# A change to a kernel

A Trainium2 kernel in Tile. Each change is traced through the code before it is run; then its result is given, and at the end why.

## The inputs

From the reference program:

~~~python
D_MODEL = 1024
BATCH = 1
SEQ = 256
DEPTH = 2
EPS = 1e-6
ROPE_THETA = 10000.0
NEG_INF = -1e30
D_FF = 2816
N_BRANCH = 3
MIX_WIDTH = 512
MLA_HEADS = 8
MLA_Q_RANK = 256
MLA_KV_RANK = 128
MLA_NOPE = 64
MLA_ROPE = 32
MLA_V = 64
MLA_QK = MLA_NOPE + MLA_ROPE
ATTN_BLOCK_Q = 128
GDN_HEADS = 4
GDN_DK = 128
GDN_DV = 128
GDN_CONV = 4
GDN_CHUNK = 64
MOBA_HEADS = 8
MOBA_DH = 64
MOBA_BLOCK = 256
MOBA_TOPK = 3
MOBA_QCHUNK = 64
IN_SPLITS = (
    MLA_Q_RANK,
    MLA_KV_RANK,
    MLA_ROPE,
    GDN_HEADS * GDN_DK,
    GDN_HEADS * GDN_DK,
    GDN_HEADS * GDN_DV,
    GDN_HEADS,
    GDN_HEADS,
    GDN_HEADS * GDN_DV,
    3 * MOBA_HEADS * MOBA_DH,
    N_BRANCH * D_MODEL,
)
D_IN = sum(IN_SPLITS)
SC_GROUPS = 8
SC_WIDTH = 512
SC_WIDTH_CONV = 3
CF_GROUPS = 8
CF_WIDTH = 512
CF_WIDTH_CONV = 31
EV_IN = 3 * SC_WIDTH + 2 * CF_WIDTH
EV_OUT_IN = SC_WIDTH + CF_WIDTH
LRU_HEADS = 8
LRU_WIDTH = 512
LRU_BLOCK = LRU_WIDTH // LRU_HEADS
LRU_CONV = 4
LRU_C = 8.0
def setup_inputs(seed=0):
    out = dict(first_inputs(seed))
    for name, value in second_inputs(seed + 1).items():
        if name != "x":
            out[name + "_2"] = value
    return out
def setup_inputs(seed=0):
    import zlib
    import numpy as np
    out = dict(_drawn_inputs(seed))
    spreads = {}
    factors = {'ffa_norm': 2.938,
     'mla_cq_norm': 8.0,
     'mla_ckv_norm': 8.0,
     'mla_q_norm': 8.0,
     'mla_k_norm': 8.0,
     'gdn_out_norm': 4.845,
     'moba_q_norm': 8.0,
     'moba_k_norm': 8.0,
     'ffb_norm': 3.761,
     'ev_cf_conv_b_2': 20.542,
     'ev_cf_ln_g_2': 21.388,
     'ev_cf_ln_b_2': 64.0,
     'od_lru_conv_b_2': 200.0,
     'od_lru_ba_2': 200.0,
     'od_lru_bx_2': 200.0,
     'od_q_norm_g_2': 143.672,
     'od_k_norm_g_2': 154.743,
     'ffn_conv_b_2': 64.0,
     'mix_norm_g_2': 2.86,
     'ffn_norm_g_2': 8.0,
     'od_lru_wa_2': 47.504,
     'od_lru_wx_2': 29.104,
     'od_lru_lam_2': 48.304,
     'od_lru_conv_w_2': 8.0}
    for name, (base, spread) in spreads.items():
        noise = np.random.default_rng([zlib.crc32(name.encode()), seed]).standard_normal(out[name].shape)
        drawn = base * np.exp(spread * noise) if base else spread * noise
        out[name] = jnp.asarray(drawn.astype(out[name].dtype))
    for name, factor in factors.items():
        out[name] = (out[name] * factor).astype(out[name].dtype)
    return out
~~~

## The kernel

This version passes the check below. Parts that the changes do not touch are left out, as marked.

~~~python
from contextlib import ExitStack
import numpy as np
import concourse.bass as bass
import concourse.tile as tile
from concourse import mybir
from concourse._compat import with_exitstack
F32 = mybir.dt.float32
F32R = mybir.dt.float32r
I32 = mybir.dt.int32
AF = mybir.ActivationFunctionType
OP = mybir.AluOpType
AX = mybir.AxisListType.X
S, D, DFF = 256, 1024, 2816
KD, KF = D // 128, DFF // 128
EPS = 1e-6
NEG = -1e30
MAGIC = float(0x5F3759DF)
DILS = ((128, 1), (512, 4), (2048, 16))
# ... lines 19 to 25 stand in the diff
    return [[(c, c + 256)] for c in starts]
_FF_IN = _mixed(*(o + c * 256 for c in range(11) for o in (0, DFF)))
_OUT = _runs((0, D))
def _rows(chunks, *kts):
    cuts = [(sum(kts[:i]), k) for i, k in enumerate(kts)]
    return [(c, cut) for c in chunks for cut in cuts]
STREAMS = {
    "ffa_w_in": _rows(_FF_IN, 8),
    "ffa_w_out": _rows(_OUT, *DOWN_KT),
    "w_in": _rows([[(0, 416), (1952, 1960)]] + [[(c, c + 512)] for c in range(2472, 4008, 512)], 4, 4)
            + _rows(_runs((416, 1952), (1960, 2472), (4008, 7080)), 8),
    "mla_w_uq": _rows([[(0, 768)]], 2),
    "mla_w_ukv": _rows([[(0, 1024)]], 1),
    "w_branch": [([(c, c + 512)], (4 * n, 4)) for n in range(3) for c in (0, 512)],
    "w_out": _rows(_OUT, 8),
    "ffb_w_in": _rows(_FF_IN, 8),
    "ffb_w_out": _rows(_OUT, *DOWN_KT),
    "ev_w_in_2": _rows(_runs((0, 2560)), 8),
    "ev_w_out_2": [(c, (k, 4)) for k in (0, 4) for c in _OUT],
    "od_w_in_2": _rows(_runs((0, 1024)), 8)
                 + [x for c in range(1024, 3328, 768)
                    for x in _rows([[(c, c + 512)]], 4, 4) + _rows(_runs((c + 512, c + 768)), 8)],
    "od_w_out_2": [(c, (k, n)) for k, n in ((0, 4), (4, 2)) for c in _OUT],
    "ffn_w_gate_2": _rows(_runs((0, DFF)), 8),
    "ffn_w_up_2": _rows(_runs((0, DFF)), 8),
    "ffn_w_down_2": _rows(_OUT, *DOWN_KT),
}
W_MOBA, W_GDN, W_Z, W_GATES = 2, 8, 14, 16
def _pack(w, chunks):
    layers, n = w.shape[0], w.shape[-1]
    w = w.reshape(layers, -1, 128, n)
    parts = []
    for l in range(layers):
        for pieces, (k0, kk) in chunks:
            v = np.concatenate([w[l, k0:k0 + kk, :, a:b] for a, b in pieces], axis=2)
            parts.append(v.transpose(1, 0, 2).reshape(-1))
    return np.concatenate(parts)
def _lay_out_params(inp):
    cols = []
    def chan(a):
        a = np.asarray(a).reshape(-1, 128)
        cols.append(a.T)
    def taps(a):
        k, c = a.shape
        cols.append(a.reshape(k, c // 128, 128).transpose(2, 1, 0).reshape(128, -1))
    def row(a):
        cols.append(np.broadcast_to(np.asarray(a).reshape(1, -1), (128, np.asarray(a).size)))
    def pad(a):
        c = np.zeros((128, 1), np.float32)
        c[:a.size, 0] = a
        cols.append(c)
    at = {}
    def put(name, f, a):
        at[name] = sum(c.shape[1] for c in cols)
        f(a)
    put("ffa_norm0", chan, inp["ffa_norm"][0])
    put("first", chan, inp["ffa_norm"][1])
    at["ffa_norm1"] = at["first"]
    for l in range(2):
        for nm in ("mix_norm", "ffb_norm", "mla_cq_norm", "mla_ckv_norm"):
            put(f"{nm}{l}", chan, inp[nm][l])
        for nm in ("mla_q_norm", "mla_k_norm"):
            put(f"{nm}{l}", pad, inp[nm][l])
            put(f"{nm}_rope{l}", row, inp[nm][l][64:96])
        for nm in ("moba_q_norm", "moba_k_norm", "gdn_a_log", "gdn_dt_bias"):
            put(f"{nm}{l}", row, inp[nm][l])
        put(f"gdn_conv{l}", taps, inp["gdn_conv"][l])
# ... lines 93 to 99 left out
    swapped = np.asarray(inp["ev_cf_conv_w_2"][0])[TAPS_HERE:TAPS_PE]
# ... lines 101 to 112 left out
def _constants():
# ... lines 114 to 116 left out
    def put(name, a):
        at[name] = sum(c.shape[1] for c in cols)
        cols.append(np.asarray(a, f).reshape(128, -1))
# ... lines 120 to 143 left out
def _all(gen):
    while True:
        try:
            next(gen)
        except StopIteration as e:
            return e.value
def _mix(main, fill, ratio):
    due = 0.0
    while True:
# ... lines 153 to 157 left out
        while due >= 1:
            due -= 1
            next(fill, None)
def _weave(*gens):
    gens = list(gens)
    while gens:
# ... lines 164 to 170 left out
def _chain(*gens):
    for g in gens:
        for _ in g:
            yield
class _Net:
# ... lines 176 to 180 left out
        ps = bass.MemoryType.PSUM
# ... lines 182 to 197 left out
    def ps(self, name="pm"):
# ... lines 199 to 201 left out
    def chunk(self, name, i, between=None):
        nc = self.nc
        if (name, i) in self.early:
            return self.early.pop((name, i))
        chunks = [(kt, sum(b - a for a, b in cols)) for cols, (_, kt) in STREAMS[name]]
# ... lines 207 to 216 left out
        step = WPIECE // cols
        for k0 in range(0, kt, step):
            kk = min(step, kt - k0)
            m = kk * cols
            if between is not None:
                between(k0)
                nc.sync.dma_start(out=st[:, k0 * cols:k0 * cols + m], in_=src(k0 * cols, m))
            s = st[:, k0 * cols:k0 * cols + m]
            hi = self.whl.tile([128, WPIECE], F32R, tag="whi", name="whi")
            lo = self.whl.tile([128, WPIECE], F32R, tag="wlo", name="wlo")
            self.hi = nc.scalar.activation(hi[:, :m], s, AF.Copy).ins
            nc.vector.tensor_tensor(lo[:, :m], s, hi[:, :m].bitcast(F32), op=OP.subtract)
            v = lambda t: t[:, :m].rearrange("p (k c) -> p k c", k=kk)
            pieces.append((k0, kk, v(hi), v(lo)))
        return pieces
    def lazy(self, name, i):
        nc = self.nc
        chunks = [(kt, sum(b - a for a, b in cols)) for cols, (_, kt) in STREAMS[name]]
        off = sum(128 * kt * cols for kt, cols in chunks[:i])
        kt, cols = chunks[i]
        step = WPIECE // cols
        got = []
        def load():
            got.append(self.wst.tile([128, WMAX], F32, tag="st", name="st"))
            nc.sync.dma_start(out=got[0][:, :kt * cols], in_=bass.AP(
                tensor=self.w[name].tensor, offset=off, ap=[[kt * cols, 128], [1, kt * cols]]))
        def part(k0):
            def high():
                kk = min(step, kt - k0)
                m = kk * cols
                src = got[0][:, k0 * cols:k0 * cols + m]
                hi = self.whl.tile([128, WPIECE], F32R, tag="whi", name="whi")
                lo = self.whl.tile([128, WPIECE], F32R, tag="wlo", name="wlo")
                nc.scalar.activation(hi[:, :m], src, AF.Copy)
                v = lambda t: t[:, :m].rearrange("p (k c) -> p k c", k=kk)
                def low():
                    nc.vector.tensor_tensor(lo[:, :m], src, hi[:, :m].bitcast(F32), op=OP.subtract)
                return (k0, kk, v(hi), v(lo)), low
            return high
        return load, [part(k0) for k0 in range(0, kt, step)]
# ... lines 257 to 261 left out
    def train(self, calls):
        last = None
        for out, a, b, kw in calls:
            if last is None:
                last = self.nc.tensor.matmul(out, a, b, **kw).ins
            else:
                with self.tc.issue_after(last):
                    last = self.nc.tensor.matmul(out, a, b, **kw).ins
    def split(self, hi, lo, src, scale=None):
        nc = self.nc
        if scale is None:
            nc.scalar.activation(hi, src, AF.Copy)
            nc.vector.tensor_tensor(lo, src, hi.bitcast(F32), op=OP.subtract)
        else:
            nc.scalar.activation(hi, src, AF.Copy, scale=scale)
            nc.vector.scalar_tensor_tensor(lo, src, scale, hi.bitcast(F32), op0=OP.mult, op1=OP.subtract)
    def rsqrt(self, v, n, name="rs"):
# ... lines 279 to 284 left out
        for _ in range(3):
# ... lines 286 to 305 left out
    def rows(self, cols, name):
# ... lines 307 to 333 left out
    def stats(self, row=True):
# ... lines 335 to 344 left out
        if row:
            self.R = self.rows(self.rc, "R")
    def xs(self, k):
        return self.xh[:, k, :], self.xl[:, k, :]
    def gather_T(self, p, xs, pieces, first, last, col=0, blocks=2):
        for k0, kk, hi, lo in pieces:
            for b in range(blocks):
                c = slice(col + b * 128, col + (b + 1) * 128)
                for k in range(kk):
                    self.mm3(p[:, b * S:(b + 1) * S], (hi[:, k, c], lo[:, k, c]), xs(k0 + k),
                             first == k0 + k and b == 0, last == k0 + k, skip_group_check=True)
                yield
    def gather_pair(self, ps, xx, pieces, first, last):
        mm = self.nc.tensor.matmul
        for k0, kk, hi, lo in pieces:
            for b, p in enumerate(ps):
                c = slice(b * 128, (b + 1) * 128)
                for k in range(kk):
                    x = xx[:, k0 + k - first]
                    mm(p, hi[:, k, c], x.rearrange("p e s -> p (e s)"), start=first == k0 + k, stop=False,
                       skip_group_check=True)
                    mm(p[:, S:], lo[:, k, c], x[:, 0, :], start=False, stop=last == k0 + k, skip_group_check=True)
    def proj_pair(self, name, i, get, nm):
        ps = [get(nm) for _ in range(2)]
        self.gather_pair(ps, self.xx, self.chunk(name, i), 0, KD - 1)
        return ps
    def gather_nat(self, p, xs, pieces, first, last, cols):
        for k0, kk, hi, lo in pieces:
            for t in range(2):
                for k in range(kk):
                    x = [a[:, t * 128:(t + 1) * 128] for a in xs(k0 + k)]
                    self.mm3(p[:, t * cols:(t + 1) * cols], x, (hi[:, k, :], lo[:, k, :]),
                             first == k0 + k and t == 0, last == k0 + k, skip_group_check=True)
                yield
    def proj_T(self, name, i, nm="pp"):
        p = self.pa(nm)
        yield from self.gather_T(p, self.xs, self.chunk(name, i), 0, KD - 1)
        return p
    def proj_nat(self, name, i, cols, nm="pn"):
        p = self.pa(nm)
        yield from self.gather_nat(p, self.xs, self.chunk(name, i), 0, KD - 1, cols)
        return p
    def wide_nat(self, name, i, cols, nm="pn"):
        ps = [self.pa(nm) for _ in range(2)]
        for j in range(2):
            for k0, kk, hi, lo in self.chunk(name, i + j):
                for t in range(2):
                    for k in range(kk):
                        m = 4 * j + k0 + k
                        x = [a[:, t * 128:(t + 1) * 128] for a in self.xs(m)]
                        self.mm3(ps[t][:, :cols], x, (hi[:, k, :], lo[:, k, :]), m == 0, m == KD - 1)
# ... lines 396 to 399 left out
    def residual(self, gain, name, layer, kts, xs, scale=None):
# ... lines 401 to 403 left out
        for c in range(4):
            pair = not callable(xs) and c < 3
            p = [self.pa("pr") for _ in range(2)] if pair else self.pa("pr")
            k0 = 0
            for j, kk in enumerate(kts):
                pieces = self.chunk(name, (layer * 4 + c) * len(kts) + j)
                if pair:
                    self.gather_pair(p, xs, pieces, -k0, sum(kts) - 1 - k0)
                else:
                    parts = xs if callable(xs) else lambda k: (xs[:, k, 0, :], xs[:, k, 1, :])
                    _all(self.gather_T(p, lambda k: parts(k0 + k), pieces, -k0, sum(kts) - 1 - k0))
                k0 += kk
# ... lines 416 to 439 left out
    def start(self, gain, weights):
# ... lines 441 to 446 left out
        first = self.pat["first"]
        dma(out=self.P[:, :first], in_=self.params[:, :first])
# ... lines 449 to 451 left out
        first_hi = self.hi
        self.early[weights[1]] = self.chunk(*weights[1])
        dma(out=self.C, in_=self.consts[:, :self.cat["dil0"]])
        dma(out=self.P[:, first:], in_=self.params[:, first:])
# ... lines 456 to 461 left out
    def ffn(self, gate, up, down, layer, scale, gain, conv=None):
        nc = self.nc
        v2 = lambda a: a.rearrange("p (b s) -> p b s", b=2)
        with ExitStack() as ctx:
            big = ctx.enter_context(self.tc.tile_pool(name="ffg", bufs=1))
            wk = ctx.enter_context(self.tc.tile_pool(name="ffw", bufs=2))
# ... lines 468 to 476 left out
            for c in range(11):
# ... lines 478 to 480 left out
                else:
                    pg = _all(self.proj_T(*gate(c), "pg"))
                if c == 0:
                    pu = _all(self.proj_T(*up(c), "pu"))
# ... lines 485 to 515 left out
    def attend_p(self, at, T, sc, nsc):
        nc = self.nc
        L = [self.ps("pL") for _ in T]
# ... lines 519 to 523 left out
        for e in range(2):
# ... lines 525 to 540 left out
            prs.append(pr)
        return prs
    def attend_o(self, at, prs, vs, po):
        nc = self.nc
        PT = []
        for pr in prs:
# ... lines 547 to 549 left out
            PT.append(at.tile([128, 384], F32, tag="PT", bufs=2, name="PT"))
# ... lines 551 to 580 left out
    def rope(self, at, x, heads, d, tabs, t):
# ... lines 582 to 584 left out
        m1, m2 = (self.work(at, heads * d).rearrange("p (h d) -> p h d", h=heads) for _ in range(2))
# ... lines 586 to 589 left out
    def rope_tables(self, pool, gain, d, name):
        out = []
        for nm in ("cos", "sin"):
# ... lines 593 to 595 left out
            out.append(t)
        return out
    def mixer(self, l, gain):
        pool = lambda ctx, name, bufs, **kw: ctx.enter_context(
            self.tc.tile_pool(name=name, bufs=bufs, reuse_waits="tile", **kw))
        with ExitStack() as ctx:
# ... lines 602 to 606 left out
            with ExitStack() as c2:
# ... lines 608 to 621 left out
                with ExitStack() as c3:
# ... lines 623 to 630 left out
                    _all(m)
# ... lines 632 to 643 left out
                _all(f2)
            with ExitStack() as c2:
# ... lines 646 to 651 left out
                us = tiles("us")
# ... lines 653 to 660 left out
                with self.tc.manual_schedule(engines={mybir.EngineType.PE}):
                    with ExitStack() as c3:
# ... lines 663 to 665 left out
                        _all(side)
                        _mix(self.gdn_solve(out, us, M), rest, 1.65)
                    cr.close()
                    with ExitStack() as c3:
                        brs[1] = _mix(self.gdn_scan(big, pool(c3, "mxj", 2), scal, out, us, got["sz"], vq), rest, 1.5)
                    _all(rest)
            with ExitStack() as c2:
# ... lines 673 to 675 left out
                _all(self.merge(l, big, mg, 1, got["gate1"], brs[1], (mh, ml)))
                self.residual(gain, "w_out", l, (8,), lambda k: (mh[:, k, :], ml[:, k, :]))
    def gates(self, l, big, out, n, c):
# ... lines 679 to 685 left out
        out.append(th)
    def merge(self, l, big, mg, n, gate, br, last=None):
        nc = self.nc
        for c in range(2):
            pieces = self.chunk("w_branch", 6 * l + 2 * n + c)
            ps = [self.pa("pb") for _ in range(2)]
            for piece in pieces:
                for b in range(2):
                    _all(self.gather_T(ps[b], lambda k: (br[0][:, k, :], br[1][:, k, :]), [piece], 0, 3, col=256 * b))
                    yield
            for b in range(2):
# ... lines 697 to 704 left out
                (nc.gpsimd if last is None else nc.vector).tensor_tensor(v, v, g, op=OP.add)
                if last is not None:
                    self.split(last[0][:, m:m + 2, :], last[1][:, m:m + 2, :], v, 0.5)
    def branch_out(self, big):
        return [big.tile([128, 4, S], F32R, tag=f"br{e}", bufs=2, name=f"br{e}") for e in "hl"]
    def mla_c(self, l, big):
        nc = self.nc
        csb = big.tile([128, 2, 424], F32, name="csb")
        ps = _all(self.wide_nat("w_in", 28 * l, 424, "pc"))
# ... lines 714 to 719 left out
    def mla_qkv(self, l, at, tmp, csb, q, kn, kv):
# ... lines 721 to 731 left out
        for _ in range(3):
# ... lines 733 to 752 left out
        ps = [[self.ps("pq") for h in range(2)] for t in range(2)]
        for k0, kk, hi, lo in self.chunk("mla_w_uq", l):
            for t in range(2):
                for h in range(2):
                    c = slice(h * 384, (h + 1) * 384)
                    self.mm3(ps[t][h][:, :384], cs(k0, t), (hi[:, 0, c], lo[:, 0, c]), k0 == 0, k0 == 1)
# ... lines 759 to 860 left out
    def gdn_gates(self, l, gp, csb):
# ... lines 862 to 876 left out
        for _ in range(2):
# ... lines 878 to 930 left out
    def gdn_keys(self, gk, at, raw, Dn, beta):
# ... lines 932 to 935 left out
        for t in range(2):
            p = self.transposes("pgk", lambda h: raw[:, h, t * 128:(t + 1) * 128])
            kr.append(gk.tile([128, 512], F32, name=f"kr{t}"))
# ... lines 939 to 950 left out
        for t in range(2):
            p = self.ps("pA")
            self.inner(p, raw, raw, t)
            A.append(gk.tile([128, 256], F32, name=f"A{t}"))
# ... lines 955 to 972 left out
    def gdn_rest(self, out, wk, raw, scal, Dt, kr, rs, vq):
# ... lines 974 to 998 left out
        for t in range(2):
# ... lines 1000 to 1002 left out
            qd.append(wk.tile([128, 512], F32, name=f"qd{t}"))
# ... lines 1004 to 1066 left out
    def gdn_solve(self, out, us, M):
# ... lines 1068 to 1070 left out
        for t in range(2):
            pw = [self.ps("pw") for _ in range(2)]
# ... lines 1073 to 1084 left out
            nc.scalar.activation(us[t], p, AF.Copy)
            yield
    def gdn_scan(self, big, wk, scal, out, us, sz, vq):
# ... lines 1088 to 1113 left out
        for c in range(4):
# ... lines 1115 to 1119 left out
            if c > 0:
# ... lines 1121 to 1124 left out
                nc.vector.tensor_tensor(vn[wr, :], us[t][wr, :], po[wr, :], op=OP.subtract)
                yield
            else:
                vn = us[t]
# ... lines 1129 to 1141 left out
                cc = slice(h * 128, (h + 1) * 128)
                mm(po[orow, cc], qkT[t][wr, h * 64:h * 64 + 64], vn[wr, cc],
                   start=(c == 0 and h == 0), stop=True, skip_group_check=True)
            nc.scalar.activation(on[orow, :], po[orow, :], AF.Copy)
            yield
            if c == 1:
                ons = [norm(0, on)]
            if c == 2:
                yield
                finish(0, ons[0])
        r = norm(1, on)
        for _ in range(4):
            yield
        finish(1, r)
        yield
        return oh, ol
    def gdn_z(self, l, big, wk):
        nc = self.nc
        sz = big.tile([128, 4, S], F32, name="sz")
        g = self.par(f"gdn_out_norm{l}", 1)
        for c in range(2):
            p = yield from self.proj_T("w_in", 28 * l + W_Z + c, "pz")
            v = sz[:, 2 * c:2 * c + 2, :]
            nc.vector.tensor_tensor(v, p.rearrange("p (b s) -> p b s", b=2), self.Rb(), op=OP.mult)
            th = wk.tile([128, 2, S], F32, tag="gth", name="zt")
            nc.scalar.activation(th, v, AF.Tanh, scale=0.5)
            nc.vector.scalar_tensor_tensor(v, th, 1.0, v, op0=OP.add, op1=OP.mult)
            nc.vector.tensor_scalar(v, v, g, 0.5, op0=OP.mult, op1=OP.mult)
        return sz
    def diagonals(self, pool):
        nc = self.nc
        n, here, there = 4 * TAPS, TAPS_HERE, TAPS_PE - TAPS_HERE
        self.cw = pool.tile([128, n], F32, name="cw")
        nc.scalar.activation(self.cw, self.par("cf_conv", n), AF.Copy, scale=0.5)
        cs = pool.tile([128, 4 * there], F32, name="cws")
        nc.scalar.activation(cs, self.par("cf_swap", 4 * there), AF.Copy, scale=0.5)
        eye = pool.tile([128, 64], F32, name="eye2")
        half = lambda c: slice(64 * c, 64 * c + 64)
        for c in range(2):
            nc.gpsimd.tensor_copy(eye[half(c), :], self.ident[half(c), half(c)])
        self.dg = pool.tile([128, 4, TAPS_PE, 64], F32, name="dg")
        for b in range(4):
            for k0, m, w in ((0, here, self.cw[:, TAPS * b:TAPS * b + here]), (here, there, cs[:, there * b:there * (b + 1)])):
                nc.gpsimd.tensor_tensor(self.dg[:, b, k0:k0 + m, :], eye.unsqueeze(1).to_broadcast([128, m, 64]),
                                        w.unsqueeze(2).to_broadcast([128, m, 64]), op=OP.mult)
    def even(self, gain):
        nc = self.nc
        v2 = lambda a: a.rearrange("p (b s) -> p b s", b=2)
        half = lambda c: slice(64 * c, 64 * c + 64)
        ET = mybir.EngineType
        with ExitStack() as ctx:
            big = ctx.enter_context(self.tc.tile_pool(name="evb", bufs=1))
            wk = ctx.enter_context(self.tc.tile_pool(name="evw", bufs=2))
            ctx.enter_context(self.tc.manual_schedule(engines={ET.PE, ET.DVE, ET.Activation}))
            yh = big.tile([128, 8, S], F32R, name="yh")
            yl = big.tile([128, 8, S], F32R, name="yl")
            ys = lambda k: (yh[:, k, :], yl[:, k, :])
            u, us = (big.tile([128, 4, S + TAPS - 1], F32, name=n) for n in ("u", "us"))
            nc.gpsimd.memset(u[:, :, 0:TAPS - 1], 0.0)
            cv = big.tile([128, 4, S], F32, name="cv")
            sq = big.tile([128, 4, S], F32, name="sq")
            RR = big.tile([128, S], F32, name="RR")
            hn = big.tile([128, 8], F32, name="hn")
            CW = lambda b, k: self.cw[:, TAPS * b + k:TAPS * b + k + 1]
            T2 = lambda n: wk.tile([128, 2, S], F32, tag=n, name=n)
            tt, stt = nc.vector.tensor_tensor, nc.vector.scalar_tensor_tensor
# ... lines 1208 to 1213 stand in the diff
                    cost, part = todo.pop(0)
                    spent[0] -= cost
                    part()
                if not todo:
                    spent[0] = 0.0
            names = [("ev_w_in_2", i) for i in (6, 8, 7, 9, 2, 4, 0, 3, 5, 1)] + [("ev_w_out_2", i) for i in range(8)]
            stream = []
            for name, i in names:
                load, parts = self.lazy(name, i)
                stream += [(load if k == 0 else None, part) for k, part in enumerate(parts)]
            ready = []
            at = [0]
            def high():
                if at[0] < len(stream):
                    load, part = stream[at[0]]
                    at[0] += 1
                    if load:
                        load()
                    piece, low = part()
# ... lines 1233 to 1240 stand in the diff
            def proj(nm):
                p = got[nm] = self.pa("p" + nm[0])
                return [lambda: step(p, self.xs, 0, KD - 1)] * 2
            def row():
                self.R = self.rows(self.rc, "R")
            def gate(c):
                def z():
                    got["z"] = T2("z")
                    tt(got["z"], v2(got[f"g{c}"]), self.Rb(), op=OP.mult)
                    nc.scalar.activation(got["z"], got["z"], AF.Tanh, scale=0.5)
                def a():
                    got["ua"] = T2("ua")
                    tt(got["ua"], v2(got[f"a{c}"]), self.Rb(), op=OP.mult)
                def out():
                    b = slice(2 * c, 2 * c + 2)
                    stt(u[:, b, TAPS - 1:], got["z"], 1.0, got["ua"], op0=OP.add, op1=OP.mult)
                    for e in range(2):
                        nc.scalar.dma_start(out=us[half(e), b, :], in_=u[half(1 - e), b, :])
                    for m in (2 * c, 2 * c + 1):
                        nc.scalar.activation(cv[:, m, :], u[:, m, TAPS - 1:], AF.Identity, scale=CW(m, TAPS - 1),
                                             bias=self.par("cf_b", 1, m))
                return (0.6, z), (0.6, a), (0.6, out)
            def taps(c):
                def tap(m, k):
                    return lambda: stt(cv[:, m, :], u[:, m, k:k + S], CW(m, k), cv[:, m, :], op0=OP.mult, op1=OP.add)
                return [(0.4, tap(m, k)) for k in range(TAPS_PE, TAPS - 1) for m in (2 * c, 2 * c + 1)]
            def train(b):
                if b % 2 == 0:
                    got["pcv", b] = [self.ps("pcv") for _ in range(2)]
                ps, e = got["pcv", b - b % 2], b % 2
                for i in range(TAPS_HERE):
                    for x, k in ((0, i), (1, TAPS_HERE + i)):
                        for r in range(2):
# ... lines 1274 to 1280 stand in the diff
                return [(0.6, one(r)) for r in range(2)]
            def scaled(c):
                def part():
                    got["t1"] = T2("t1")
                    tt(got["t1"], v2(got[f"c{c}"]), self.Rb(R=RR), op=OP.mult)
                return 0.6, part
            def short(c):
                def cx():
                    got["cx"] = wk.tile([128, 2, S + 2], F32, tag="cx", name="cx")
                    nc.gpsimd.memset(got["cx"][:, :, 0:2], 0.0)
                    tt(got["cx"][:, :, 2:], v2(got[f"x{c}"]), got["t1"], op=OP.mult)
                    got["cs"] = T2("cs")
                    for b in range(2):
                        nc.scalar.activation(got["cs"][:, b, :], got["cx"][:, b, 2:], AF.Copy,
                                             scale=self.par("sc_conv", 1, 3 * (2 * c + b) + 2))
                def tap(b, k):
                    def part():
                        o = got["cs"][:, b, :]
                        stt(o, got["cx"][:, b, k:k + S], self.par("sc_conv", 1, 3 * (2 * c + b) + k), o, op0=OP.mult, op1=OP.add)
                        if (b, k) == (1, 0):
                            nc.gpsimd.tensor_tensor(got["cs"], got["cs"], self.Rb(), op=OP.mult)
                    return part
                return [(0.6, cx)] + [(0.4, tap(b, k)) for k in (1, 0) for b in range(2)]
            def gated(c):
                def y():
                    got["y"] = T2("y")
                    tt(got["y"], v2(got[f"b{c}"]), got["cs"], op=OP.mult)
                    nc.scalar.activation(yh[:, 2 * c:2 * c + 2, :], got["y"], AF.Copy)
                def low():
                    tt(yl[:, 2 * c:2 * c + 2, :], got["y"], yh[:, 2 * c:2 * c + 2, :].bitcast(F32), op=OP.subtract)
                return (0.6, y), (0.6, low)
            def mean():
                pm = self.ps("pmean")
                for k in range(4):
                    nc.tensor.matmul(pm[:, :S], self.ones, cv[:, k, :], start=(k == 0), stop=(k == 3))
                def less():
                    m = wk.tile([128, S], F32, tag="mean", name="mean")
# ... lines 1318 to 1324 stand in the diff
                    for k in range(4):
                        nc.tensor.matmul(p[:, t:t + 1], sq[:, k, t * 128:(t + 1) * 128], self.ones[:, 0:1],
                                         start=(k == 0), stop=(k == 3))
                def root():
# ... lines 1329 to 1335 stand in the diff
                    nc.tensor.matmul(p[:, t * 128:(t + 1) * 128], got["r"][:, t:t + 1].to_broadcast([128, 128]),
                                     self.ident, start=True, stop=True)
                def copy():
                    got["RL"] = self.nrm.tile([128, S], F32, tag="R", bufs=2, name="RL")
                    nc.vector.tensor_copy(got["RL"], p[:, :S])
                def norm(b):
                    def part():
                        vv = cv[:, b:b + 2, :]
                        tt(vv, vv, self.Rb(R=got["RL"]), op=OP.mult)
                        th = got["th", b] = T2("th")
                        for e in range(2):
                            nc.scalar.activation(th[:, e, :], cv[:, b + e, :], AF.Tanh, scale=hn[:, b + e:b + e + 1],
                                                 bias=hn[:, 4 + b + e:5 + b + e])
                        for m in (b, b + 1):
                            nc.vector.tensor_scalar(cv[:, m, :], cv[:, m, :], self.par("ln_g", 1, m),
                                                    self.par("ln_b", 1, m), op0=OP.mult, op1=OP.add)
                    return part
                def out(b):
                    def part():
                        th = got["th", b]
                        stt(th, th, 1.0, cv[:, b:b + 2, :], op0=OP.add, op1=OP.mult)
                        nc.scalar.activation(yh[:, 4 + b:6 + b, :], th, AF.Copy, scale=0.5)
                        stt(yl[:, 4 + b:6 + b, :], th, 0.5, yh[:, 4 + b:6 + b, :].bitcast(F32), op0=OP.mult, op1=OP.subtract)
                    return part
                add((0.4, copy), (1.4, norm(0)), (1.4, norm(2)), (1.4, out(0)), (1.4, out(2)))
            lows = [high() for _ in range(2)]
            for low in lows:
                low()
            nc.vector.tensor_scalar(hn, self.par("ln_g", 8), 0.5, None, op0=OP.mult)
            a0, a1 = proj("a0")
            a0()
            self.stats(row=False)
            a1()
            row()
            g0, g1 = proj("g0")
            g0()
            add(gate(0)[1], (0.4, lambda: tt(RR, self.R, self.R, op=OP.mult)))
            g1()
            add(gate(0)[0], gate(0)[2])
            a0, a1 = proj("a1")
            a0()
            add(*taps(0))
            a1()
            g0, g1 = proj("g1")
            g0()
            train(0)
            todo.insert(0, gate(1)[1])
            g1()
            todo.insert(0, gate(1)[0])
            train(1)
            todo.insert(0, gate(1)[2])
            c0, c1 = proj("c0")
            c0()
            add(*join(0), *taps(1))
            c1()
            todo.insert(0, scaled(0))
            x0, x1 = proj("x0")
            x0()
            x1()
            todo[:0] = short(0)
            train(2)
            b0, b1 = proj("b0")
            b0()
            b1()
            todo[:0] = gated(0)
            train(3)
            add(*join(1))
# ... lines 1403 to 1428 stand in the diff
                    self.update(gain, c - 1, ps[c - 1])
            self.update(gain, 3, ps[3])
    def odd(self, gain):
        nc = self.nc
        v2 = lambda a: a.rearrange("p (b s) -> p b s", b=2)
        with ExitStack() as ctx:
            big = ctx.enter_context(self.tc.tile_pool(name="odb", bufs=1))
            wk = ctx.enter_context(self.tc.tile_pool(name="odw", bufs=2))
            yh = big.tile([128, 6, S], F32R, name="yh")
            yl = big.tile([128, 6, S], F32R, name="yl")
            wa, wx = (big.tile([128, 4, 128], F32, name=nm) for nm in ("wa", "wx"))
            for w, src in ((wa, self.lru[0]), (wx, self.lru[1])):
                nc.gpsimd.memset(w, 0.0)
                for e in range(2):
                    nc.scalar.dma_start(out=w[64 * e:64 * e + 64, :, 64 * e:64 * e + 64],
                                        in_=src[0, e::2].rearrange("h i j -> i h j"))
            dil = big.tile([128, 1152], F32, name="dil")
            nc.scalar.dma_start(out=dil, in_=self.consts[:, self.cat["dil0"]:])
            xc = big.tile([128, 4, S], F32, name="xc")
            hs = big.tile([128, 4, S], F32, name="lh")
            qT, kT, q, k, v = (big.tile([128, 3, 2, S], F32, name=nm) for nm in ("qT", "kT", "q", "k", "v"))
            gqk = big.tile([128, 1], F32, name="gqk")
            nc.vector.scalar_tensor_tensor(gqk, self.par("od_q_norm_g_2", 1), 0.125, self.par("od_k_norm_g_2", 1),
                                           op0=OP.mult, op1=OP.mult)
            ys = lambda k: (yh[:, k, :], yl[:, k, :])
            def lru_x():
                ps = []
                for c in range(2):
                    ps.append((yield from self.proj_T("od_w_in_2", c, "plx")))
                self.stats()
                return ps
            def lru_conv(c, p):
                z = wk.tile([128, 2, S + 3], F32, tag="lz", name="lz")
                nc.gpsimd.memset(z[:, :, 0:3], 0.0)
                nc.vector.tensor_tensor(z[:, :, 3:], v2(p), self.Rb(), op=OP.mult)
                W = lambda m, k: self.par("lru_conv", 1, 4 * m + k)
                for b in range(2):
                    m = 2 * c + b
                    nc.scalar.activation(xc[:, m, :], z[:, b, 3:], AF.Identity, scale=W(m, 3),
                                         bias=self.par("lru_conv_b", 1, m))
                for k in (2, 1, 0):
                    for b in range(2):
                        m = 2 * c + b
                        nc.vector.scalar_tensor_tensor(xc[:, m, :], z[:, b, k:k + S], W(m, k), xc[:, m, :],
                                                       op0=OP.mult, op1=OP.add)
                yield
            def qkv(i, z):
                ss = self.tiny.tile([128, 24], F32, tag="ss24", bufs=2, name="ssd")
                for g in range(3):
                    if g == 0:
                        ps = yield from self.wide_nat("od_w_in_2", 4 + 3 * i, 512, "pd")
                        for t in range(2):
                            nc.scalar.activation(z[:, 0:2, t, :], v2(ps[t]), AF.Copy, scale=self.rc[:, t:t + 1])
                    elif g == 2:
                        p = yield from self.proj_nat("od_w_in_2", 6 + 3 * i, 256, "pd")
                        self.nat_heads(z[:, g], p, 256)
                    if i == 2:
                        continue
                    junk = wk.tile([128, 512], F32, tag="junk", name="junk")
                    nc.scalar.activation(junk, z[:, g].rearrange("p t c -> p (t c)"), AF.Square)
                    nc.vector.reduce_sum(ss[:, 8 * g:8 * g + 8], junk.rearrange("p (a d) -> p a d", d=64), axis=AX)
                if i == 2:
                    return
                nc.vector.tensor_scalar(ss, ss, 1.0 / 64, EPS, op0=OP.mult, op1=OP.add)
                r = self.rsqrt(ss, 24, "rd")
                for g in range(3):
                    zz = z[:, g].rearrange("p t (h d) -> p (t h) d", h=4)
# ... lines 1496 to 1523 left out
            def lru_out():
                for c in range(2):
                    ps.append(self.pa("pr"))
                    yield from self.gather_T(ps[c], ys, self.chunk("od_w_out_2", c), 0, 5)
            px = _all(lru_x())
# ... lines 1529 to 1532 left out
            _all(turned)
            _all(core)
            turned = turn(1, k, kT)
            _mix(lru_gate(), turned, 0.5)
            _all(turned)
# ... lines 1538 to 1540 left out
            _all(fill)
            self.norm_begin(gain)
            for c in range(4):
                if c > 1:
                    ps.append(self.pa("pr"))
                    _all(self.gather_T(ps[c], ys, self.chunk("od_w_out_2", c), 0, 5))
                _all(self.gather_T(ps[c], lambda k: ys(4 + k), self.chunk("od_w_out_2", 4 + c), -4, 1))
                self.update(gain, c, ps[c])
    def dil_attn(self, wk, dil, qT, kT, v, yh, yl, PTs, values):
        nc = self.nc
        spans = (slice(0, 384), slice(384, 1152))
        rows = [slice(64 * e, 64 * e + 64) for e in range(2)]
        def first(j, out):
            T = lambda nm: self.tiny.tile([128, 4], F32, tag=f"d{nm}", name=f"d{nm}")
            pr = [wk.tile([128, 1152], F32, tag="dpr", bufs=4, name="dpr") for _ in range(2)]
            mx, sm = [T("mx") for _ in range(2)], [T("sm") for _ in range(2)]
            for i, (gs, t, n) in enumerate((((0, 1, 2), 0, 128), ((0, 1), 1, 256), ((2,), 1, 256))):
                L = [self.ps(f"pdL{i}") for _ in range(2)]
                self.train([(L[e][:, a * n:(a + 1) * n], qT[rows[e], g, j, t * 128:(t + 1) * 128],
                             kT[rows[e], g, j, 0:n], dict(start=True, stop=True))
# ... lines 1561 to 1576 left out
            out.append(pr)
        prs = []
        yield from first(0, prs)
        for j in range(2):
            if j == 0:
                yield from first(1, prs)
            PT = {}
# ... lines 1584 to 1591 left out
            _all(values)
            po = self.ps("pdo")
            self.train([(po[rows[e], q], v[:, g, t, (2 * j + e) * 64:(2 * j + e + 1) * 64], PT[g, e][:, c],
# ... lines 1595 to 1703 left out
~~~

## The check

Each version is built for the chip and then run in the instruction-level simulator with its race detector on. The run must end, and the outputs must be finite and agree with the reference within bounds. A version can fail by a data race, a semaphore race, a deadlock, NaN or inf, wrong values, a read of memory that it has not written, or a refusal by the build. The simulator fills memory that was never written with NaN and refuses most reads of bytes that still belong to an earlier tile. Tile gives a tile its slot at its first write; tiles of one tag take their slots in the order in which the code first writes them, while other ready work may be reordered; a deadlock over slots is found when the kernel is built. The race detector takes semaphore waits and drains, with what follows from them, as order. Queue order serves between TensorE's matmuls and transposes, except in the row-tile case below; on another engine it does not order a compute instruction's write after an earlier compute instruction's read, whatever the distance. It also counts as data races, when nothing orders them, two engines on one PSUM bank and 32-partition quadrant, reads included; two matmuls from different row tiles of one tiling mode into one bank and quadrant; and two Pool instructions in which different Q7 cores both read or both write the same 16 partitions, the cores being counted from each operand's start partition. A wait on an engine's compute instruction covers its earlier compute instructions. Most reads of SBUF or PSUM bytes last written under another tensor's name are refused, padding included.

## Change 1, to the kernel above

~~~diff
--- before.py
+++ after.py
@@ -19,7 +19,7 @@
 DOWN_KT = (8, 7, 7)
 WMAX = 2048
 WPIECE = 1024
-TAPS, TAPS_HERE, TAPS_PE = 31, 10, 20
+TAPS, TAPS_HERE, TAPS_PE = 31, 9, 18
 def _runs(*spans):
     return [[(c, c + 256)] for a, b in spans for c in range(a, b, 256)]
 def _mixed(*starts):
@@ -1208,6 +1208,9 @@
             todo, got, spent = [], {}, [0.0]
             def add(*parts):
                 todo.extend(parts)
+            def drain():
+                while todo:
+                    pump(todo[0][0])
             def pump(us):
                 spent[0] += us
                 while todo and spent[0] >= 0.5 * todo[0][0]:
@@ -1233,8 +1236,11 @@
                     ready.append(piece)
                     return low
                 return lambda: None
-            def step(p, xs, first, last, us=1.6):
-                _all(self.gather_T(p, xs, [ready.pop(0)], first, last))
+            def step(p, xs, first, last, us=1.6, rows=4):
+                k0, kk, hi, lo = ready.pop(0)
+                for k in range(0, kk, rows):
+                    piece = (k0 + k, rows, hi[:, k:k + rows, :], lo[:, k:k + rows, :])
+                    _all(self.gather_T(p, xs, [piece], first, last))
                 low = high()
                 pump(us)
                 low()
@@ -1274,7 +1280,7 @@
                             nc.tensor.matmul(ps[r][half(r ^ x), e * S:(e + 1) * S], self.dg[half(r), b, k, :],
                                              (us if x else u)[half(r), b, k:k + S], start=(i == 0),
                                              stop=(i == TAPS_HERE - 1), skip_group_check=True)
-                pump(4.0)
+                pump(3.6)
             def join(c):
                 def one(r):
                     return lambda: tt(cv[:, 2 * c:2 * c + 2, :], cv[:, 2 * c:2 * c + 2, :], v2(got["pcv", 2 * c][r]), op=OP.add)
@@ -1318,7 +1324,7 @@
                     nc.scalar.activation(m, pm[:, :S], AF.Copy, scale=1.0 / 512)
                     tt(cv, cv, m.unsqueeze(1).to_broadcast([128, 4, S]), op=OP.subtract)
                     nc.scalar.activation(sq, cv, AF.Square)
-                add((1.2, less))
+                todo.insert(0, (1.2, less))
             def var():
                 p = self.ps("pvar")
                 for t in range(2):
@@ -1329,7 +1335,7 @@
                     v = self.tiny.tile([128, 2], F32, tag="vms", name="vln")
                     nc.vector.tensor_scalar(v, p[:, 0:2], 1.0 / 512, EPS, op0=OP.mult, op1=OP.add)
                     got["r"] = self.rsqrt(v, 2, "rln")
-                add((2.4, root))
+                todo.insert(0, (2.4, root))
             def scale_rows():
                 p = self.ps("prow")
                 for t in range(2):
@@ -1403,26 +1409,26 @@
             c0, c1 = proj("c1")
             c0()
             c1()
-            todo.insert(0, scaled(1))
+            todo.append(scaled(1))
+            drain()
+            mean()
             x0, x1 = proj("x1")
             x0()
+            var()
             x1()
-            add(*short(1))
+            todo[:0] = short(1)
             b0, b1 = proj("b1")
             b0()
-            mean()
+            scale_rows()
             b1()
-            todo[:0] = gated(1)
-            pump(2.0)
-            var()
+            for _, part in gated(1):
+                part()
             self.norm_begin(gain)
             ps = []
             for c in range(4):
                 ps.append(self.pa("pr"))
-                step(ps[c], ys, 0, 7)
-                if c == 1:
-                    scale_rows()
-            pump(9.0)
+                step(ps[c], ys, 0, 7, rows=2 if c == 0 else 4)
+            drain()
             for c in range(4):
                 step(ps[c], lambda k: ys(4 + k), -4, 3, 0.0)
                 if c > 0:
~~~

### Trace

1. The diff in order.
 - Constants: `TAPS_HERE` 10→9 and `TAPS_PE` 20→18. Touches `cf_swap`, `cws`, `dg`, the conv matmul loop and the DVE tap range.
 - `drain()`: empties `todo` through `pump`.
 - `step`: gains `rows=4` and cuts a piece into sub-pieces along k.
 - `train`: `pump(4.0)` becomes `pump(3.6)`.
 - `mean`, `var`: `less` and `root` go to the front of `todo`.
 - Tail: `scaled(1)` appended, `drain()`, `mean()` before x1, `var()` between its halves, `scale_rows()` between b1's halves, `gated(1)` run directly, `rows=2` for output chunk 0, final `drain()`.

2. Tap coverage. `train` uses `(0, i), (1, TAPS_HERE + i)` for i=0..8: taps 0..8 from `u` and 9..17 from `us`. `taps` runs `range(TAPS_PE, TAPS - 1)`, 18..29. The Activation seeds `cv` with `CW(m, TAPS - 1)`, tap 30. All 31 appear once. In `diagonals`, here=9 and there=9; `dg` is [128,4,18,64], filled at k 0..8 from `self.cw` and 9..17 from `cs`, whose slice `there*b:there*(b+1)` ends at 36, its width. The host side takes `[TAPS_HERE:TAPS_PE]`, 9 rows, so `par("cf_swap", 36)` matches 4×9. Lines 101 to 112, which lay it out, are left out. Last k read is 17, inside 18.

3. PSUM flags of `train`. Row half r writes only `ps[r]`, so different row tiles stay in different banks. Start is at i=0, once per output half, and the halves lie in different quadrants. For e=1 the start clears bits over e=0's columns, but that group ended at i=8, and the Trainium skill's PSUM page says that only bits are cleared, not data. Stop is now at i=8, the last trip.

4. Does the smaller pump leave a part behind whose result or PSUM slot is needed? By hand, costs subtracted when `spent >= 0.5*cost`:
 - `taps(0)` is 24 parts of 0.4. a1's second half takes 4 (20 left), g1's first half 4 (16), `train(0)` with 3.6 takes 9 (7).
 - `gate(1)[1]` first, 1.6: 0.6, then two taps (5 left, 0.2 over; float rounding may move one tap).
 - `gate(1)[0]`, then 3.6: 3.8−0.6=3.2, five taps, empty, `spent`=0. The next step runs `gate(1)[2]`, so `u` blocks 2 and 3 and their `us` copies are emitted before `train(2)`.
 - `join(0)` and `taps(1)`: 1.6 takes both joins and one tap (23). With `scaled(0)`: 0.6 and two taps (21, 0.2 over). x0's second half: four (17).
 - `short(0)` costs 2.2; `train(2)` leaves 3.8−2.2=1.6, four taps (13). b0's halves: 8 (5).
 - `gated(0)` 1.2 and five taps 2.0 fit in 3.6. Empty after `train(3)`.
 - `join(1)` runs in c1's first half.
 No gate result is overwritten early: `gate(0)[2]` has run before `gate(1)[1]` reassigns `got["ua"]`.

5. `drain()`: does it end? A part leaves `spent` at least −0.5 of its cost, each further `pump(todo[0][0])` adds a positive amount, so the front part is reached. When the list empties, `if not todo: spent[0] = 0.0`. Here it holds `scaled(1)` alone: `got["c1"]` is complete, `short(0)` has already used the old `got["t1"]`. One trip.

6. `mean()` now comes early. It reads all four `cv` blocks. The emitted writers are the Activation seeds, `taps(0)`, `taps(1)`, `join(0)` and `join(1)`, all ahead by step 4, and `drain()` guarantees it even if rounding shifts a tap. `less` later subtracts in place; that DVE write comes after the matmul reads in the code, and Tile tracks the write after read.

7. `less` before `var`. Is `sq` written before its matmuls? `todo=[less 1.2]`; x1's first half pumps 1.6 ≥ 0.6, so `less` runs and writes `sq`. `var()` then reads it and inserts `root` 2.4. The second half pumps 1.6 ≥ 1.2, so `root` sets `got["r"]` and the list is empty. Had `spent` been negative this could miss, but both pumps start from 0.0 by step 5. Then `short(1)` is queued; b1's first half pumps 1.6: cx 0.6, taps to about 0.2. `scale_rows()` reads `got["r"]`, set.

8. `gated(1)` directly: is `got["cs"]` finished? `scale_rows` appends copy, norm(0), norm(2), out(0), out(2) behind the remaining taps. b1's second half has about 1.8: two taps (1.0), copy (0.6), norm(0) needs 0.7 and waits. If rounding let a third tap run earlier, −0.2+1.6=1.4, one tap gives the same 1.0. The tap `(1, 0)` with the GpSimd multiply is therefore emitted. y reads b1's bank after both halves, writes `yh` blocks 2,3; low reads that `yh` and writes `yl`. GpSimd touches only SBUF.

9. `rows` slicing. `ev_w_in_2` has kt=8, cols=256, `WPIECE // cols`=4: pieces k0=0 and 4, kk=4. `ev_w_out_2` has kt=4: one piece, kk=4. rows=4 gives one sub-piece equal to the old one. rows=2 gives (0,2) and (2,2). For these the order is b0 k0,1; b1 k0,1; b0 k2,3; b1 k2,3. Start only at k=0,b=0: the whole bank's bits clear, b1's k=0 then overwrites, later ones accumulate. No second start clears a partial sum. Stop at 7 is never met in this loop. The second loop has first=−4, last=3: no start, stop at k=3. Twenty input steps and eight output steps use 28 pieces of the stream of 28.

10. Does PE order wait on a later reader? Every pa tile's reader (gate, scaled, short, gated) is emitted before the four output tiles are written: c1 in `drain`, x1 in b1's first half, b1 in the direct `gated(1)`. pmean, pvar and prow are released by `less`, `root` and copy, all ahead of `norm_begin`. `pcv` of blocks 2,3 is released by `join(1)` before pmean. The pool sizes are in left-out lines, but no reader sits behind a new writer waiting for its slot.

11. Output phase. Spent 0.6. Chunk 0: 2.2, norm(0) →0.8, norm(2) →−0.6. Chunk 1: 1.0, out(0) →−0.4. Chunk 2: 1.2, out(2), empty. `drain()` then finds nothing, and `yh`, `yl` blocks 4..7 are emitted before the second loop reads them. Two `th` tiles live on a tag of two buffers fit. `RL` is first written by copy, after the last use of `self.Rb()` by `short(1)`, and takes one of the two R buffers. `norm_begin`'s body is left out; its place relative to copy moved.

12. Weighing. Space shrinks in `dg` and `cws`. The riskiest new access is `mean()` reading `cv` before x1, closed by `drain()` with `join(1)` and all taps queued ahead; next is `var()` reading `sq`, closed by `todo.insert(0, (1.2, less))` and the 1.6 pump from zero. No printed line leads to a fault; the remainder is the left-out parameter layout and `norm_begin`. The forecast is a pass.

Verdict before the run: it passes the check (chance of passing: 90 in 100).

### Result

The version passed the check. It also gave the right result on a Trainium2 chip.

## Why change 1 passed

A near version read memory that it had not written, or went out of bounds:

~~~text
RuntimeError: Attempt to read data for sbuf tensor yh_15058 (id: 1931) accessed memory that's potentially conflicting with
  - gx_13244 (line 469, 
~~~

From that version to this one:

~~~diff
--- before.py
+++ after.py
@@ -1237,6 +1237,9 @@
                     return low
                 return lambda: None
-            def step(p, xs, first, last, us=1.6):
-                _all(self.gather_T(p, xs, [ready.pop(0)], first, last))
+            def step(p, xs, first, last, us=1.6, rows=4):
+                k0, kk, hi, lo = ready.pop(0)
+                for k in range(0, kk, rows):
+                    piece = (k0 + k, rows, hi[:, k:k + rows, :], lo[:, k:k + rows, :])
+                    _all(self.gather_T(p, xs, [piece], first, last))
                 low = high()
                 pump(us)
@@ -1419,10 +1422,11 @@
             scale_rows()
             b1()
-            todo[:0] = gated(1)
+            for _, part in gated(1):
+                part()
             self.norm_begin(gain)
             ps = []
             for c in range(4):
                 ps.append(self.pa("pr"))
-                step(ps[c], ys, 0, 7)
+                step(ps[c], ys, 0, 7, rows=2 if c == 0 else 4)
             drain()
             for c in range(4):
~~~

The tightest place is chunk 0 of the output loop. `step(ps[c], ys, 0, 7, ...)` emits its matmuls first and calls `pump(us)` only afterwards, and those matmuls read `yh` and `yl` blocks 0 to 3. Blocks 2 and 3 are written only by `gated(1)`. This version runs `for _, part in gated(1): part()` before the loop, so both writers are emitted ahead of the read.

The near version has `todo[:0] = gated(1)` there, with no pump before chunk 0. Its matmuls are therefore traced before the queued writers, and the first `pump` comes after the read. The message refuses a read of `yh` whose bytes still conflict with an earlier tile, `gx`. The reader is likely a chunk 0 matmul on block 2 or 3; the message does not name the instruction.

The other differing lines, `rows=2` and the slicing in `step`, read the same blocks in another order and cannot supply a missing writer. The rule comes from the code: a queued closure writes nothing until `pump` calls it, and Tile sees accesses in the order traced. The check's refusal of another tensor's bytes does the rest.

The trace in hindsight. Step 8 decided it only in part: it notes that `gated(1)` writes `yh` blocks 2 and 3 directly, but never says that chunk 0 reads them before its own pump. Step 12 names `mean()` as riskiest instead. Step 4 has one wrong count: "0.6, then two taps (5 left, 0.2 over" misses that the rounded sum lies just above 0.2, so `>=` admits a third tap: 4 left, −0.2. It follows that `train(1)` runs four taps, from 3.4−0.6=2.8, and not "3.8−0.6=3.2, five taps"; the list is empty either way. The later near-ties fall the other way: from exactly 0.0, 1.6−0.6−0.4−0.4 rounds to just below 0.2, so step 4's 21 and 17 and the "taps to about 0.2" of step 7 stand. Steps 2, 10 and 11 lean on left-out lines (parameter layout, pool sizes, `norm_begin`, `rows`); the pass settles those for this build.

To carry over. When work is moved into or out of a deferred queue, check that each closure writing a tile is called before the first traced read, especially where a helper pumps only after its own reads.
